# A change to a kernel

A Trainium2 kernel in raw Bass. Each change is traced through the code before it is run; then its result is given, and at the end why.

## The inputs

From the reference program:

~~~python
D_MODEL = 1024
BATCH = 1
SEQ = 256
DEPTH = 1
HEAD_DIM = 64
DIFF_WIDTH = D_MODEL // 2
DIFF_V_DIM = 2 * HEAD_DIM
N_DIFF_HEADS = DIFF_WIDTH // DIFF_V_DIM
MOBA_WIDTH = D_MODEL - DIFF_WIDTH
N_MOBA_HEADS = MOBA_WIDTH // HEAD_DIM
MIX_WIDTH = DIFF_WIDTH + MOBA_WIDTH
DQ_COLS = N_DIFF_HEADS * 2 * HEAD_DIM
DK_COLS = N_DIFF_HEADS * 2 * HEAD_DIM
DV_COLS = N_DIFF_HEADS * DIFF_V_DIM
MQ_COLS = N_MOBA_HEADS * HEAD_DIM
MK_COLS = N_MOBA_HEADS * HEAD_DIM
MV_COLS = N_MOBA_HEADS * HEAD_DIM
IN_WIDTH = DQ_COLS + DK_COLS + DV_COLS + MQ_COLS + MK_COLS + MV_COLS
Q_BLOCK = 128
MOBA_Q_BLOCK = 64
MOBA_BLOCK = 256
MOBA_TOPK = 3
N_BUCKETS = 32
MAX_DISTANCE = 128
N_BIAS_HEADS = N_DIFF_HEADS + N_MOBA_HEADS
N_GROUPS = 4
EXPERTS_PER_GROUP = 8
N_EXPERTS = N_GROUPS * EXPERTS_PER_GROUP
EXPERT_TOPK = 2
EXPERT_FF = D_MODEL // 2
EPS = 1e-6
NEG = -1e30
kernel_name = "hymba_diff_moba_hmoe_block"
_drawn_inputs = setup_inputs
def setup_inputs(seed: int = 0) -> dict:
    key = jax.random.key(seed)
    ks = jax.random.split(key, 24)
    f32 = jnp.float32
    nrm = lambda k, shape, s: jax.random.normal(k, shape, f32) * s
    gain = lambda k, shape: 1.0 + 0.05 * jax.random.normal(k, shape, f32)
    d = D_MODEL
    return {
        "x": nrm(ks[0], (BATCH, SEQ, d), 1.0),
        "c": nrm(ks[1], (BATCH, d), 1.0),
        "w_ada": nrm(ks[2], (DEPTH, d, 6 * d), 0.5 * d ** -0.5),
        "b_ada": nrm(ks[3], (DEPTH, 6 * d), 0.01),
        "pre_mix_gain": gain(ks[4], (DEPTH, d)),
        "post_mix_gain": gain(ks[5], (DEPTH, d)),
        "pre_ffn_gain": gain(ks[6], (DEPTH, d)),
        "post_ffn_gain": gain(ks[7], (DEPTH, d)),
        "w_in": nrm(ks[8], (DEPTH, d, IN_WIDTH), d ** -0.5),
        "lambda_q1": nrm(ks[9], (DEPTH, HEAD_DIM), 0.1),
        "lambda_k1": nrm(ks[10], (DEPTH, HEAD_DIM), 0.1),
        "lambda_q2": nrm(ks[11], (DEPTH, HEAD_DIM), 0.1),
        "lambda_k2": nrm(ks[12], (DEPTH, HEAD_DIM), 0.1),
        "diff_head_gain": gain(ks[13], (DEPTH, DIFF_V_DIM)),
        "w_out": nrm(ks[14], (DEPTH, MIX_WIDTH, d), MIX_WIDTH ** -0.5),
        "rel_bias": nrm(ks[15], (N_BUCKETS, N_BIAS_HEADS), 0.5),
        "w_group": nrm(ks[16], (DEPTH, d, N_GROUPS), d ** -0.5),
        "b_group": nrm(ks[17], (DEPTH, N_GROUPS), 0.01),
        "w_expert": nrm(ks[18], (DEPTH, d, N_EXPERTS), d ** -0.5),
        "b_expert": nrm(ks[19], (DEPTH, N_EXPERTS), 0.01),
        "w_gate": nrm(ks[20], (DEPTH, N_EXPERTS, d, EXPERT_FF), d ** -0.5),
        "w_up": nrm(ks[21], (DEPTH, N_EXPERTS, d, EXPERT_FF), d ** -0.5),
        "w_down": nrm(ks[22], (DEPTH, N_EXPERTS, EXPERT_FF, d), EXPERT_FF ** -0.5),
    }
def setup_inputs(seed=0):
    import zlib
    import numpy as np
    out = dict(_drawn_inputs(seed))
    spreads = {}
    factors = {'post_ffn_gain': 4.15,
     'lambda_q1': 8.0,
     'lambda_k1': 2.767,
     'b_group': 3.262,
     'b_expert': 2.959}
    for name, (base, spread) in spreads.items():
        noise = np.random.default_rng([zlib.crc32(name.encode()), seed]).standard_normal(out[name].shape)
        drawn = base * np.exp(spread * noise) if base else spread * noise
        out[name] = jnp.asarray(drawn.astype(out[name].dtype))
    for name, factor in factors.items():
        out[name] = (out[name] * factor).astype(out[name].dtype)
    return out
~~~

## The kernel

This version passes the check below. Parts that the changes do not touch are left out, as marked.

~~~python
import math
from contextlib import ExitStack
import concourse.bass as bass
from concourse import mybir
P = 128
SEQ, D = 256, 1024
TT = SEQ // P
DC = D // P
HEAD = 64
N_DIFF, N_MOBA = 4, 8
N_BIAS = N_DIFF + N_MOBA
PAIRS = N_DIFF + N_MOBA // 2
# ... lines 13 to 15 left out
FF = D // 2
# ... lines 17 to 19 left out
UW = 2048
RING = 12
AHEAD = 2
IN_FLIGHT = 3
HALF = 512
UPE = 6
UPT = 2 * UPE
SLOTS = 64
PASSES = SEQ // SLOTS
TURNS = N_EXPERTS // 2
# ... lines 30 to 43 left out
UNITS = prologue_units()
BASE = len(UNITS)
UNIT_AT = {u: n for n, u in enumerate(UNITS)}
ADA_ORDER = [u for u in UNITS if u[0] == "ada"]
def slot_of(n):
    return n % RING
# ... lines 50 to 65 left out
def build(nc, x, c, w_ada, b_ada, pre_mix_gain, post_mix_gain, pre_ffn_gain, post_ffn_gain, w_in,
# ... lines 67 to 69 left out
    ALU, ACT, AX = mybir.AluOpType, mybir.ActivationFunctionType, mybir.AxisListType
    ctx = ExitStack()
    with ctx:
        def sb(name, shape, dt=f32, at=ctx):
            return at.enter_context(nc.sbuf_tensor(name, shape, dt))
        def sem(name):
            return ctx.enter_context(nc.semaphore(name))
        W = [sb(f"W{slot}", [P, UW]) for slot in range(RING)]
        X = sb("X", [P, TT, D])
        Hn = sb("Hn", [P, TT, D])
        G2 = sb("G2", [P, D])
        ident = sb("ident", [P, P])
        ones = sb("ones", [P, P])
        ident16 = sb("ident16", [P, P], bf16)
        slot_no = sb("slot_no", [P, 2 * TT * SLOTS])
        num32 = sb("num32", [P, TT, N_EXPERTS])
        gcols = sb("gcols", [P, DC])
# ... lines 87 to 92 stand in the diff
        wr = sb("wr", [P, DC, N_GROUPS + N_EXPERTS])
        brow = sb("brow", [1, N_GROUPS + N_EXPERTS])
        LE = N_EXPERTS + 1
        PG = sb("PG", [P, LE, 4, TT])
        posm = PG[:, :, 0, :].rearrange("p e t -> p t e")
        def gates(part):
            return PG[:, 0:N_EXPERTS, 1 + part, :].rearrange("p e t -> p t e")
        cur = sb("cur", [P, 2, 2, TT])
        cur16 = sb("cur16", [P, 2, 2, 3, TT], bf16)
        gate16 = sb("gate16", [P, TT, N_EXPERTS], bf16)
# ... lines 103 to 109 left out
        toe = sb("toe", [P, N_BIAS, SEQ], at=early)
        S = sb("S", [P, 2, 2, 3 * P], at=early)
        PT = sb("PT", [P, 2, 3 * P], at=early)
        tabT = sb("tabT", [N_BIAS, N_BUCKETS], at=early)
        line = sb("line", [N_BIAS, 3 * P], at=early)
        gain = sb("gain", [P, 3, D], at=early)
        before = gain[:, 0, 0:P]
        qkT = sb("qkT", [P, 16, SEQ], at=early)
        hT = sb("hT", [P, DC, SEQ], at=early)
        MOD = sb("MOD", [P, 6 * D], at=early)
# ... lines 120 to 125 stand in the diff
        V = [sb(f"V{n}", [P, UW]) for n in range(len(SPARES))]
        H3 = sb("H3", [P, 3, TT, D], bf16)
        GU = sb("GU", [P, 2 * FF])
        XT = sb("XT", [P, DC, 2 * SLOTS])
        SG = sb("SG", [P, FC, 2 * SLOTS])
        HT = sb("HT", [P, FC, 2 * SLOTS])
        YH = sb("YH", [P, D], f32r)
        YL = sb("YL", [P, D], f32r)
        OH = sb("OH", [P, 2, TT, 2 * SLOTS], bf16)
        ST = sb("ST", [P, 2, SEQ], f32r)
        gcol = sb("gcol", [P, 2])
        junk = W[0][:, 0:D]
        PS = ctx.enter_context(nc.psum_tensor("PS", [P, 8, 512], f32))
        OUT = PS[:, 0:4, :].rearrange("p (t n) f -> p t (n f)", t=TT)
        ACC = PS[:, 4:8, :].rearrange("p (t n) f -> p t (n f)", t=TT)
# ... lines 141 to 147 stand in the diff
            sem(n) for n in ("c_mm", "gain_mm", "gcol_ready", "scale_mm", "scale_ready", "shift_mm", "shift_ready", "hT_act", "hT_dve"))
        xT_mm = sem("xT_mm")
        x_in = [sem(f"x_in{t}") for t in range(TT)]
        c_in, ada_b_in, ada_b_rest, pre_gain_in, gain_in, tab_in, lam_in = (
            sem(n) for n in ("c_in", "ada_b_in", "ada_b_rest", "pre_gain_in", "gain_in", "tab_in", "lam_in"))
        router_in, hgain_in, line_out, toe_in = (sem(n) for n in ("router_in", "hgain_in", "line_out", "toe_in"))
        mod_zero, rest_zero, consts, table_set, pool_step = (sem(n) for n in ("mod_zero", "rest_zero", "consts", "table_set", "pool_step"))
        c_silu, mod_mm, mod_row = (sem(n) for n in ("c_silu", "mod_mm", "mod_row"))
        stat_sq, stat_std, stat_inv = sem("stat_sq"), sem("stat_std"), sem("stat_inv")
        h_ready, hT_mm, hT_ready = sem("h_ready"), sem("hT_mm"), sem("hT_ready")
        proj_ready, lam_sum, lam_exp, lam_ready = (sem(n) for n in ("proj_ready", "lam_sum", "lam_exp", "lam_ready"))
        score_mm, score_read, negmax, exp_ready, prob_ready = (sem(n) for n in ("score_mm", "score_read", "negmax", "exp_ready", "prob_ready"))
        pt_mm, pt_ready, pv_mm, y_ready = (sem(n) for n in ("pt_mm", "pt_ready", "pv_mm", "y_ready"))
        sq_mm, rms_ready, inv_rms, diag_ready, rms_mm, ydiff_ready = (
            sem(n) for n in ("sq_mm", "rms_ready", "inv_rms", "diag_ready", "rms_mm", "ydiff_ready"))
        out_mm, x2_ready, logit_mm, dve_step = (sem(n) for n in ("out_mm", "x2_ready", "logit_mm", "dve_step"))
        group_sub, group_exp, pair_sub, pair_exp = (sem(n) for n in ("group_sub", "group_exp", "pair_sub", "pair_exp"))
        gate_turned = sem("gate_turned")
        out_half, y_sq, y_sum, h_half = sem("out_half"), sem("y_sq"), sem("y_sum"), sem("h_half")
        first_onehot, gates_ready, pg_filled = (sem(n) for n in ("first_onehot", "gates_ready", "pg_filled"))
        routed, pos_mm, placed = (sem(n) for n in ("routed", "pos_mm", "placed"))
        unit_used = [sem("even_used"), sem("odd_used")]
        onehot_ready, prep_mm, gather_mm, scatT_ready, xt_act, xt_dve = (
            sem(n) for n in ("onehot_ready", "prep_mm", "gather_mm", "scatT_ready", "xt_act", "xt_dve"))
        gu_read, gt_mm, silu_ready, hid_ready = (sem(n) for n in ("gu_read", "gt_mm", "silu_ready", "hid_ready"))
        zero_ready, part_ready, rest_ready, h3_ready = (
            sem(n) for n in ("zero_ready", "part_ready", "rest_ready", "h3_ready"))
        yh_ready, yl_ready, scat_mm = sem("yh_ready"), sem("yl_ready"), sem("scat_mm")
        gu_half, yh_half, yl_half = sem("gu_half"), sem("yh_half"), sem("yl_half")
        down_half = [sem("even_down_half"), sem("odd_down_half")]
        cur_ready, pass_shift, final_row, stored = sem("cur_ready"), sem("pass_shift"), sem("final_row"), sem("stored")
        final_scaled = sem("final_scaled")
        gained, warm = sem("gained"), sem("warm")
        block = ctx.enter_context(nc.Block())
        def projection_bank(b, half):
            return 4 + half if b == 1 else half
        def value_bank(g):
# ... lines 185 to 192 stand in the diff
                two(i)
            two(LAST_TWO)
        def spread_columns(v):
            return v.rearrange("p e (t o) -> p t e o", o=1).to_broadcast([P, TT, 2, SLOTS])
        def most_tokens(eng):
            eng.wait_ge(placed, 1)
            return eng.value_load(maxcnt[0:1, 0:1], min_val=0, max_val=SEQ)
        def more_passes(eng, most, one_pass, p=1):
            with eng.If(most > SLOTS * p):
# ... lines 202 to 219 left out
        def unit_at(i, odd, v, p):
            return V[SPARES.index(v)] if is_spare(i, odd, v, p) else W[slot_of(BASE + v)]
        def unit_arrived(eng, i, odd, v, p):
# ... lines 223 to 226 left out
            eng.wait_ge(unit_in[slot_of(BASE + v)], i * 32 + 16 * fills)
# ... lines 228 to 233 left out
                v = w.rearrange("l e (h p k) f -> h (l e) p (k f)", p=P, h=2)[u % 2]
            else:
                v = w_down.rearrange("l e (h p k) f -> h (l e) p (k f)", p=P, h=2)[u - 4]
            return v[bass.ds(e, 1)].rearrange("a p f -> (a p) f")
        @block.sync
        def _(sp):
            def load(n, source):
                k = source.shape[1]
                sp.dma_start(W[slot_of(n)][:].rearrange("p (k f) -> p k f", k=k), source).then_inc(unit_in[slot_of(n)], 16)
# ... lines 243 to 257 stand in the diff
                    sp.wait_ge(unit_in[slot_of(n - IN_FLIGHT)], 16 * uses_of(n - IN_FLIGHT))
                elif n >= AHEAD:
                    sp.wait_ge(unit_in[n - AHEAD], 16)
                if kind == "first":
                    at = a * D + b // 2 * HALF
                    rows = w_ada[0].rearrange("(k p) n -> p k n", p=P)[:, 4 * (b % 2):4 * (b % 2) + 4, at:at + HALF]
                    for pair, landed in ((0, first_in[n]), (1, unit_in[n])):
                        sp.dma_start(W[n][:, 2 * pair * HALF:2 * (pair + 1) * HALF].rearrange("p (k f) -> p k f", k=2),
                                     rows[:, 2 * pair:2 * pair + 2, :]).then_inc(landed, 16)
                elif kind == "ada":
                    load(n, w_ada[0, b * P:(b + 1) * P, a * UW:(a + 1) * UW].rearrange("p (k f) -> p k f", k=1))
                elif kind == "win":
# ... lines 270 to 272 left out
            def fetch(v, e, into, landed):
                sp.dma_start(into[:], unit_source(e, v // 2)).then_inc(landed, 16)
            def stream(p):
                first = TURNS * UPE * p
                for v in range(UPT):
                    if p == 0 and v in SPARES:
                        sp.wait_ge(pt_mm, PAIRS)
                        if v > SPARES[1]:
                            sp.wait_ge(pv_mm, PAIRS)
                            sp.wait_ge(gained, 2)
# ... lines 283 to 286 left out
                    else:
                        sp.wait_ge(unit_used[v % 2], first - UPE + v // 2 + 1)
                    fetch(v, v % 2, W[slot_of(BASE + v)], unit_in[slot_of(BASE + v)])
                if p == 0:
# ... lines 291 to 293 left out
                    for v in range(UPT):
                        if v not in SPARES:
                            sp.wait_ge(unit_used[v % 2], v // 2 + 1)
                            fetch(v, 2 + v % 2, W[slot_of(BASE + v)], unit_in[slot_of(BASE + v)])
                with sp.Fori(2 if p == 0 else 1, TURNS) as i:
                    for v in range(UPT):
                        sp.wait_ge(unit_used[v % 2], i * UPE + (first + v // 2 + 1 - UPE))
# ... lines 301 to 304 left out
            for part in range(2 * TT):
                t, cols = part // 2, slice(part % 2 * 512, part % 2 * 512 + 512)
                sp.wait_ge(final_row, part + 1)
                sp.dma_start(out_v[:, t, cols], Hn[:, t, cols]).then_inc(stored, 16)
            sp.wait_ge(stored, 16 * 2 * TT)
        @block.gpsimd
        def _(pool):
            def on_all(row, n):
                return bass.AP(row.tensor, row.offset, [[0, P], [1, n]])
            nc.gpsimd.memset(ones[:], 1.0).then_inc(pool_step, 1)
            nc.gpsimd.memset(epsb[:], EPS).then_inc(consts, 1)
            pool.wait_ge(pool_step, 1)
            nc.gpsimd.affine_select(out=ident[:], in_=ones[:], compare_op=ALU.is_equal, fill=0.0, base=0,
                                    pattern=[[-1, P]], channel_multiplier=1).then_inc(consts, 1)
            nc.gpsimd.affine_select(out=before, in_=ones[:], compare_op=ALU.is_gt, fill=0.0, base=0,
                                    pattern=[[1, P]], channel_multiplier=-1).then_inc(consts, 1)
            nc.gpsimd.iota(slot_no[:], pattern=[[0, 2 * TT], [1, SLOTS]], base=0, channel_multiplier=0,
                           allow_small_or_imprecise_dtypes=True).then_inc(consts, 1)
            nc.gpsimd.iota(num32[:], pattern=[[0, TT], [1, N_EXPERTS]], base=-64, channel_multiplier=0,
                           allow_small_or_imprecise_dtypes=True).then_inc(consts, 1)
            nc.gpsimd.memset(S[:, 0, 0, 0:2 * P], 0.0).then_inc(bank_zero, 1)
            nc.gpsimd.memset(MOD[:, 2 * D:], 0.0).then_inc(rest_zero, 1)
# ... lines 327 to 330 left out
            for lo, hi, b in spread:
                nc.gpsimd.tensor_scalar(line[:, P - 1 + lo:P + hi], ones[0:N_BIAS, 0:1].to_broadcast([N_BIAS, hi - lo + 1]),
                                        tabT[:, b:b + 1], None, ALU.mult).then_inc(table_set, 1)
# ... lines 334 to 336 left out
            pool.wait_ge(unit_in[slot_of(UNIT_AT["win", 2, 1])], 16 * uses_of(UNIT_AT["win", 2, 1]))
            pool.dma_start(toe[:], bass.AP(line_dram.tensor, 0, [[1, P], [3 * P, N_BIAS], [1, SEQ]])).then_inc(toe_in, 16)
            pool.wait_ge(unit_in[slot_of(UNIT_AT["win", 5, 1])], 16 * uses_of(UNIT_AT["win", 5, 1]))
            with nc.allow_non_contiguous_dma(reason="router columns"):
                pool.dma_start(gain[:, 1, :], on_all(post_mix_gain, D)).then_inc(gain_in, 16)
                pool.dma_start(gain[:, 2, :], on_all(pre_ffn_gain, D)).then_inc(gain_in, 16)
                pool.dma_start(G2[:], on_all(post_ffn_gain, D)).then_inc(gain_in, 16)
# ... lines 344 to 347 left out
            pool.wait_ge(consts, 2)
            nc.gpsimd.tensor_copy(ident16[:], ident[:]).then_inc(consts, 1)
            nc.gpsimd.tensor_copy(before16[:], before).then_inc(consts, 1)
            nc.gpsimd.tensor_copy(ones16[:], ones[:]).then_inc(consts, 1)
# ... lines 352 to 356 left out
            nc.gpsimd.tensor_tensor(diag, ident[:].rearrange("p (o q) -> p o q", o=1).to_broadcast([P, n, P]),
                                    st[:, 56:56 + n].rearrange("p (n o) -> p n o", o=1).to_broadcast([P, n, P]),
                                    ALU.mult).then_inc(diag_ready, 1)
            pool.wait_ge(gain_in, 48)
            pool.wait_ge(mod_row, 1)
            nc.gpsimd.tensor_tensor(MOD[:, 2 * D:3 * D], MOD[:, 2 * D:3 * D], gain[:, 1, :], ALU.mult).then_inc(gained, 1)
            pool.wait_ge(mod_row, 3)
            nc.gpsimd.tensor_tensor(MOD[:, 4 * D:5 * D], MOD[:, 4 * D:5 * D], gain[:, 2, :], ALU.mult).then_inc(gained, 1)
            pool.wait_ge(mod_row, 4)
            nc.gpsimd.tensor_tensor(G2[:], G2[:], MOD[:, 5 * D:], ALU.mult).then_inc(gained, 1)
            def column(turn, buf):
                nc.gpsimd.tensor_copy(cur[:, buf, :, :], PG[:, bass.ds(turn * 2, 2), 0, :]).then_inc(cur_ready, 1)
# ... lines 369 to 379 left out
            def one_pass(p):
                at = TURNS * p
# ... lines 382 to 386 left out
                else:
                    pool.wait_ge(pass_shift, p)
                    pool.wait_ge(prep_mm, TURNS * p)
                    pool.wait_ge(cur_ready, at)
                    column(0, 0)
                    prepare(0, 0, at + 1, TURNS * p)
                prepare(1, 1, at + 2, TURNS * p + 1)
                with pool.Fori(1, LAST_TWO) as i:
                    for odd in (0, 1):
                        n = turns_before(i, odd, p)
                        pool.wait_ge(prep_mm, n - 1)
                        prepare(i * 2 + odd, odd, i * 2 + (odd + 1 + at), n)
                for odd in (0, 1):
                    n = turns_before(LAST_TWO, odd, p)
                    pool.wait_ge(prep_mm, n - 1)
                    prepare(2 * LAST_TWO + odd, odd, 2 * LAST_TWO + odd + 1 + at, n)
            all_passes(pool, one_pass)
        @block.scalar
        def _(act):
            def broadcast(row, n):
                return bass.AP(row.tensor, row.offset, [[0, P], [1, n]])
            with nc.allow_non_contiguous_dma(reason="small columns"):
                act.dma_start(cR, c.rearrange("b (k p) -> (b k) p", p=P)).then_inc(c_in, 16)
# ... lines 410 to 418 stand in the diff
                act.dma_start(MOD[0:1, 2 * D:], b_ada[:, 2 * D:]).then_inc(ada_b_rest, 16)
                act.wait_ge(gain_mm, 1)
                nc.scalar.copy(gcols[:], PS[:, 1, 0:DC]).then_inc(gcol_ready, 1)
            def root_mean(n, source, squares):
                nc.scalar.activation(squares, source, ACT.Square, accum_out=st[:, n:n + 1]).then_inc(stat_sq, 1)
                act.wait_ge(stat_sq, n + 1)
                nc.scalar.activation(st[:, n:n + 1], st[:, n:n + 1], ACT.Sqrt, bias=epsb[:], scale=1.0 / D).then_inc(stat_std, 1)
            act.wait_ge(consts, 1)
            nc.scalar.activation(st[:, 14:15], epsb[:], ACT.Sqrt).then_inc(warm, 1)
            for t in range(TT):
                act.wait_ge(x_in[t], 16)
                root_mean(t, X[:, t, :], Hn[:, t, :])
# ... lines 431 to 441 stand in the diff
                                         bias=shcol[:, k:k + 1], scale=scol[:, k:k + 1]).then_inc(hT_act, 1)
            def projection(half):
                b, h = half // 2, half % 2
                act.wait_ge(win_used, half + 1)
                bank = PS[:, projection_bank(b, h), :]
                if b in (2, 5):
                    nc.scalar.copy(Hn[:, h, (b // 3) * 512:(b // 3) * 512 + 512], bank).then_inc(proj_ready, 1)
                else:
                    chunk = {0: 0, 1: 4, 3: 8, 4: 12}[b] + 2 * h
                    bank = bank.rearrange("p (s t) -> p s t", t=SEQ)
                    nc.scalar.mul(qkT[:, chunk:chunk + 2, :], bank,
                                  HEAD ** -0.5 if b in (0, 3) else 1.0).then_inc(proj_ready, 1)
            def exps(g):
                act.wait_ge(negmax, 2 * (g + 1))
                for m in range(2):
                    for t, cols in ((0, slice(0, P)), (1, slice(P, 3 * P))):
                        col = 16 + 8 * (g % 2) + 2 * t + m
                        nc.scalar.activation(S[:, g % 2, m, cols], S[:, g % 2, m, cols], ACT.Exp,
                                             bias=st[:, col:col + 1],
                                             accum_out=st[:, col + 4:col + 5]).then_inc(exp_ready, 1)
            def transposed(g):
# ... lines 463 to 466 left out
                nc.scalar.copy(PT[:, 0:maps, :], PS[:, 4:4 + maps, 0:3 * P]).then_inc(pt_ready, 1)
            def outputs(g):
                act.wait_ge(pv_mm, g + 1)
                y = PS[:, value_bank(g), 0:SEQ]
                nc.scalar.copy(qkT[:, output_chunk(g), :], y).then_inc(y_ready, 1)
# ... lines 472 to 498 left out
            def mod_row_copy(part):
                act.wait_ge(mod_mm, part - 1)
                into = MOD[:, part * D:(part + 1) * D]
                if part == 4:
                    nc.scalar.activation(into, PS[:, 0:2, :].rearrange("p b f -> p (b f)"), ACT.Identity,
                                         bias=ones[:, 0:1]).then_inc(mod_row, 1)
                else:
                    nc.scalar.copy(into, PS[:, 0:2, :].rearrange("p b f -> p (b f)")).then_inc(mod_row, 1)
# ... lines 507 to 564 left out
            def one_pass(p):
# ... lines 566 to 571 left out
                def tokens(n):
                    act.wait_ge(gather_mm, n * 2 + 1)
                    nc.scalar.copy(XT[:, 0:4, :], PS[:, 2, :].rearrange("p (k s) -> p k s", k=4)).then_inc(xt_act, 1)
                def gate_half(n):
                    both_used(act, n * UPE + 2)
                    nc.scalar.copy(GU[:, 0:FF], PS[:, 0, :]).then_inc(gu_half, 1)
                def up_half(n):
                    both_used(act, n * UPE + 4)
                    nc.scalar.copy(GU[:, FF:2 * FF], PS[:, 1, :]).then_inc(gu_read, 1)
# ... lines 581 to 587 left out
                def silu(n):
                    act.wait_ge(gate_turned, n + 1)
                    nc.scalar.activation(SG[:].rearrange("p k s -> p (k s)"), PS[:, 0, :], ACT.Silu).then_inc(silu_ready, 1)
                def slots(n, buf, used, bank=0):
# ... lines 592 to 594 left out
                    nc.scalar.copy(ST[:, buf, :], PS[:, bank, :].bitcast(bf16)[:, 0:SEQ]).then_inc(scatT_ready, 1)
                    for which in (0, 1):
                        rows = slice(which * SLOTS, (which + 1) * SLOTS)
                        nc.scalar.copy(gcol[rows, buf:buf + 1], PS[rows, bank, SEQ + which:SEQ + which + 1]).then_inc(scatT_ready, 1)
# ... lines 599 to 614 left out
                end = TURNS * (p + 1)
                up_half(end - 1)
                nc.scalar.activation(st[:, 14:15], epsb[:], ACT.Sqrt).then_inc(warm, 1)
                last_output(0, UPE * end)
                last_output(1, UPE * end)
                if p:
                    act.wait_ge(scat_mm, end)
# ... lines 622 to 629 left out
        def _(dve):
            steps = [0]
            def link(ins):
                steps[0] += 1
                ins.then_inc(dve_step, 1)
                dve.wait_ge(dve_step, steps[0])
            def ada(n):
                _, a, k = ADA_ORDER[n]
                at = UNIT_AT[ADA_ORDER[n]]
                dve.wait_ge(unit_in[slot_of(at)], 16 * uses_of(at))
                if n:
                    dve.wait_ge(ada_used, n)
# ... lines 642 to 689 stand in the diff
            link(nc.vector.tensor_tensor(lams[:, 0:2, :], lams[:, 0:2, :], lams[:, 2:4, :], ALU.mult))
            nc.vector.tensor_reduce(st[:, 8:10], lams[:, 0:2, :], AX.X, ALU.add).then_inc(lam_sum, 1)
            ada(2)
            dve.wait_ge(lam_exp, 1)
            link(nc.vector.tensor_tensor(st[:, 12:13], st[:, 11:12], st[:, 10:11], ALU.subtract))
            link(nc.vector.tensor_scalar(st[:, 13:14], st[:, 12:13], -LAMBDA_INIT, None, ALU.add))
            dve.wait_ge(hgain_in, 16)
            link(nc.vector.tensor_scalar(hgain[:], hgain[:], 1.0 - LAMBDA_INIT, None, ALU.mult))
            dve.wait_ge(toe_in, 16)
            def scores(g):
# ... lines 700 to 703 left out
                for t, cols, j in ((0, slice(0, P), slice(P - 1, None, -1)), (1, slice(P, 3 * P), slice(2 * P - 1, None, -1))):
                    if g < N_DIFF:
                        bias = toe[:, g:g + 1, j].to_broadcast([P, 2, cols.stop - cols.start])
# ... lines 707 to 709 left out
                    nc.vector.tensor_tensor(S[:, g % 2, :, cols], PS[:, 2:4, cols], bias, ALU.add).then_inc(score_read, 1)
                for t, cols in ((0, slice(0, P)), (1, slice(P, 3 * P))):
                    dve.wait_ge(score_read, 2 * g + 1 + t)
                    nc.vector.tensor_reduce(st[:, s0 + 2 * t:s0 + 2 * t + 2], S[:, g % 2, :, cols], AX.X, ALU.max,
                                            negate=True).then_inc(negmax, 1)
            def probabilities(g):
# ... lines 716 to 722 left out
                for t, cols in ((0, slice(0, P)), (1, slice(P, 3 * P))):
# ... lines 724 to 733 left out
                    if g < N_DIFF:
                        nc.vector.tensor_tensor(S[:, g % 2, 0, cols], S[:, g % 2, 0, cols], S[:, g % 2, 1, cols],
                                                ALU.add).then_inc(prob_ready, 2)
# ... lines 737 to 746 left out
            def scale_diff(half):
                dve.wait_ge(rms_mm, half + 1)
                yd = qkT[:, 2 * half:2 * half + 2, :].rearrange("p h t -> p (h t)")
                nc.vector.scalar_tensor_tensor(yd, yd, hgain[:], PS[:, 7, :], ALU.mult, ALU.mult).then_inc(ydiff_ready, 1)
# ... lines 751 to 757 left out
            nc.vector.scalar_tensor_tensor(X[:, 0, :], Hn[:, 0, :], st[:, 50:51], X[:, 0, :], ALU.mult, ALU.add).then_inc(x2_ready, 1)
# ... lines 759 to 762 left out
            nc.vector.scalar_tensor_tensor(Hn[:, 0, :], Hn[:, 0, :], st[:, 51:52], MOD[:, 3 * D:4 * D],
                                           ALU.mult, ALU.add).then_inc(h_ready, 1)
# ... lines 765 to 846 left out
            def gate_parts():
# ... lines 848 to 858 left out
                for part in range(3):
# ... lines 860 to 863 left out
                    else:
                        nc.vector.tensor_copy(gates(part), R[3]).then_inc(gates_ready, 1)
            def one_pass(p):
                if p:
                    dve.wait_ge(scat_mm, TURNS * p)
                    dve.wait_ge(onehot_ready, ONEHOTS * TURNS * p)
                    nc.vector.tensor_scalar(PG[:, :, 0, :], PG[:, :, 0, :], -float(SLOTS), None, ALU.add).then_inc(pass_shift, 1)
                def output_low(buf, done):
                    dve.wait_ge(yh_ready, done)
                    nc.vector.scalar_tensor_tensor(YL[:], PS[:, 2:4, :].rearrange("p b f -> p (b f)"), gcol[:, buf:buf + 1],
                                                   YH[:].bitcast(f32), ALU.mult, ALU.subtract).then_inc(yl_ready, 1)
                def last_output(half, done):
# ... lines 876 to 878 left out
                    else:
                        dve.wait_ge(yh_ready, done)
                    nc.vector.scalar_tensor_tensor(YL[:, cols], PS[:, 2 + half, :], gcol[:, 1:2], YH[:, cols].bitcast(f32),
                                                   ALU.mult, ALU.subtract).then_inc(yl_ready if half else yl_half, 1)
# ... lines 883 to 887 left out
                def hidden(n):
                    dve.wait_ge(silu_ready, n + 1)
                    dve.wait_ge(gt_mm, n + 1)
                    nc.vector.tensor_tensor(HT[:].rearrange("p k s -> p (k s)"), SG[:].rearrange("p k s -> p (k s)"),
                                            PS[:, 1, :], ALU.mult).then_inc(hid_ready, 1)
# ... lines 893 to 914 left out
            nc.vector.tensor_tensor(Hn[:, 1, :], ACC[:, 1, :], G2[:], ALU.mult).then_inc(final_scaled, 1)
            dve.wait_ge(stat_sq, 7)
            link(nc.vector.tensor_tensor(Hn[:, 0, :], ACC[:, 0, :], G2[:], ALU.mult))
            dve.wait_ge(final_scaled, 1)
            for t in range(TT):
                inverse(6 + t)
                dve.wait_ge(stat_inv, 7 + t)
                for half in range(2):
                    cols = slice(half * 512, half * 512 + 512)
                    nc.vector.scalar_tensor_tensor(Hn[:, t, cols], Hn[:, t, cols], st[:, 54 + t:55 + t], X[:, t, cols],
                                                   ALU.mult, ALU.add).then_inc(final_row, 1)
        @block.tensor
        def _(pe):
            def arrived(unit):
                at = UNIT_AT[unit]
                pe.wait_ge(unit_in[slot_of(at)], 16 * uses_of(at))
            pe.wait_ge(consts, 5)
            def sum_rows(parts, first_bank):
                for b, part in enumerate(parts):
                    last = nc.tensor.matmul(PS[:, first_bank + b, :], ones[:], part, start=True, stop=True)
                last.then_inc(mod_mm, 1)
            def mod_parts(a):
                return [MOD[:, a * D + 512 * b:a * D + 512 * b + 512] for b in range(2)]
            def column(out, rows, gate):
                pe.wait_ge(gate, 16)
                return nc.tensor.matmul(out, rows, ident[0:DC, 0:DC], start=True, stop=True)
            column(PS[:, 0, 0:DC], cR, c_in).then_inc(c_mm, 1)
            column(PS[:, 1, 0:DC], gainR, pre_gain_in).then_inc(gain_mm, 1)
            def transpose_h(t, before_h, bank):
                pe.wait_ge(h_ready, before_h + t + 1)
                for half in range(2):
                    for k in range(4):
# ... lines 947 to 989 stand in the diff
                        last = nc.tensor.matmul(PS[:, projection_bank(b, s // 2), (s % 2) * SEQ:(s % 2 + 1) * SEQ], w[:, c0:c0 + P], hT[:, k, :],
# ... lines 991 to 997 stand in the diff
                    for k in range(4 * half, 4 * half + 4):
# ... lines 999 to 1005 stand in the diff
            clear(1)
# ... lines 1007 to 1016 stand in the diff
                arrived(("win", b, 0))
                arrived(("win", b, 1))
                if b >= 2:
                    pe.wait_ge(proj_ready, 2 * (b - (2 if b == 2 else 1)) + half + 1)
                w = [W[slot_of(UNIT_AT["win", b, k // 4])][:, (k % 4) * 512:(k % 4 + 1) * 512] for k in range(DC)]
                bank = projection_bank(b, half)
                if b in (2, 5):
                    for k in range(DC):
                        last = nc.tensor.matmul(PS[:, bank, :], hT[:, k, half * P:(half + 1) * P], w[k],
                                                start=(k == 0), stop=(k == DC - 1))
                else:
                    for s in range(2):
                        c0 = (2 * half + s) * P
                        for k in range(DC):
                            last = nc.tensor.matmul(PS[:, bank, s * SEQ:(s + 1) * SEQ], w[k][:, c0:c0 + P], hT[:, k, :],
                                                    start=(k == 0), stop=(k == DC - 1))
                last.then_inc(win_used, 1)
            def last_values(half, rows):
                if rows[0] == 0:
# ... lines 1036 to 1038 left out
                for k in rows:
                    w = W[slot_of(UNIT_AT["win", 5, k // 4])][:, (k % 4) * 512:(k % 4 + 1) * 512]
                    last = nc.tensor.matmul(PS[:, projection_bank(5, half), :], hT[:, k, half * P:(half + 1) * P], w,
                                            start=(k == 0), stop=(k == DC - 1))
                if rows[-1] == DC - 1:
                    last.then_inc(win_used, 1)
# ... lines 1045 to 1087 left out
            def sum_part(a):
                pe.wait_ge(ada_used, DC * (a // 2))
# ... lines 1090 to 1205 left out
            def one_pass(p):
                def gather(n, buf, turn):
# ... lines 1208 to 1215 left out
                    for k in range(DC):
                        first = k // 4 * FF + k % 4
# ... lines 1218 to 1224 left out
                def turn_over_half(up, done):
                    for k in range(FC):
                        first = up * FF + k // 2 * 2 * P + k % 2
# ... lines 1228 to 1258 left out
                def gate_up(n, i, odd):
# ... lines 1260 to 1263 left out
                    for u in range(4):
# ... lines 1265 to 1272 left out
                        for q in range(4):
                            k = 4 * (u % 2) + q
                            for which in (0, 1):
                                rows = halves_of(which)
# ... lines 1277 to 1281 left out
                def down(n, i, odd):
                    pe.wait_ge(hid_ready, n + 1)
                    for u in (4, 5):
                        for which in (0, 1):
                            unit_arrived(pe, i, odd, unit_of(u, which), p)
                        for q in range(4):
                            k = 2 * (u - 4) + q // 2
                            for which in (0, 1):
                                rows = halves_of(which)
# ... lines 1291 to 1295 left out
                def last_down(n):
                    pe.wait_ge(hid_ready, n + 1)
                    for u in (4, 5):
                        for which in (0, 1):
                            unit_arrived(pe, LAST_TWO, 1, unit_of(u, which), p)
                        for q in ((0, 1, 2, 3) if u == 4 else (0, 2, 1, 3)):
                            k = 2 * (u - 4) + q // 2
                            for which in (0, 1):
                                rows = halves_of(which)
# ... lines 1305 to 1343 left out
                end = TURNS * (p + 1)
# ... lines 1345 to 1368 left out
~~~

## The check

Each version is built for the chip and then run in the instruction-level simulator with its race detector on. The run must end, and the outputs must be finite and agree with the reference within bounds. A version can fail by a data race, a semaphore race, a deadlock, NaN or inf, wrong values, a read of memory that it has not written, or a refusal by the build. The simulator fills memory that was never written with NaN and refuses most reads of bytes that still belong to an earlier tile. The race detector takes semaphore waits and drains, with what follows from them, as order. Queue order serves between TensorE's matmuls and transposes, except in the row-tile case below; on another engine it does not order a compute instruction's write after an earlier compute instruction's read, whatever the distance. It also counts as data races, when nothing orders them, two engines on one PSUM bank and 32-partition quadrant, reads included; two matmuls from different row tiles of one tiling mode into one bank and quadrant; and two Pool instructions in which different Q7 cores both read or both write the same 16 partitions, the cores being counted from each operand's start partition. A wait on an engine's compute instruction covers its earlier compute instructions. Most reads of SBUF or PSUM bytes last written under another tensor's name are refused, padding included.

## Change 1, to the kernel above

~~~diff
--- before.py
+++ after.py
@@ -87,6 +87,7 @@
         scol = sb("scol", [P, DC])
         shcol = sb("shcol", [P, DC])
         cS = sb("cS", [P, DC])
+        pick = sb("pick", [P, 1])
         st = sb("st", [P, 64])
         epsb = sb("epsb", [P, 1])
         hgain = sb("hgain", [P, 1])
@@ -120,6 +121,7 @@
         cR, gainR = PT[0:DC, 1, 0:P], PT[0:DC, 1, P:2 * P]
         scaleR, shiftR = PT[0:DC, 1, 2 * P:3 * P], PT[0:DC, 0, 2 * P:3 * P]
         lams = PT[:, 0, 0:4 * HEAD].rearrange("p (n d) -> p n d", n=4)
+        cS32 = S[:, 1, 1, 0:DC * 32].rearrange("p (k q) -> p k q", q=32)
         early.close()
         sq = MOD[:, 0:D]
         diag = MOD[:, D:2 * D].rearrange("p (n q) -> p n q", n=N_DIFF * TT)
@@ -141,7 +143,8 @@
         line_dram = nc.dram_tensor("line_dram", [N_BIAS, 3 * P], f32).ap()
         unit_in = [sem(f"unit_in{s}") for s in range(RING)]
         spare_in = {u: sem(f"spare_in{u}") for u in SPARES}
-        ada_used, first_used, win_used = sem("ada_used"), sem("first_used"), sem("win_used")
+        ada_used, rows_mm, win_used = sem("ada_used"), sem("rows_mm"), sem("win_used")
+        rows_act, rows_dve, pick_ready = sem("rows_act"), sem("rows_dve"), sem("pick_ready")
         first_in = {n: sem(f"first_in{n}") for n, unit in enumerate(UNITS) if unit[0] == "first"}
         bank_zero = sem("bank_zero")
         c_mm, gain_mm, gcol_ready, scale_mm, scale_ready, shift_mm, shift_ready, hT_act, hT_dve = (
@@ -185,8 +188,8 @@
             return 6 + g % 2 if g < N_DIFF else 6
         def output_chunk(g):
             return g if g < N_DIFF else 4 + g
-        ON_TENSOR = (2, 3, 6, 7)
-        FIRST_DONE = {(1, 0): 2, (1, 1): 4, (0, 0): 8, (0, 1): 13, (1, 2): 17, (1, 3): 21, (0, 2): 25, (0, 3): 30}
+        def rows_done(part, half):
+            return 4 * (2 * half + 2 - part)
         def by_twos(eng, two):
             two(0)
             with eng.Fori(1, LAST_TWO) as i:
@@ -243,15 +246,15 @@
             def wait_reader(n):
                 kind, a, b = UNITS[n]
                 if kind == "first":
-                    sp.wait_ge(first_used, FIRST_DONE[a, b])
-                    if a == 1:
-                        sp.wait_ge(scale_mm, b // 2 + 1)
+                    sp.wait_ge(rows_mm, rows_done(a, b // 2))
                 elif kind == "ada":
                     sp.wait_ge(ada_used, ADA_ORDER.index(UNITS[n]) + 1)
                 elif kind == "win":
                     sp.wait_ge(win_used, 2 * (a + 1))
                 else:
                     sp.wait_ge(out_mm, TT)
+            for t in range(TT):
+                sp.dma_start(X[:, t, :], x[0, t * P:(t + 1) * P, :]).then_inc(x_in[t], 16)
             for n, (kind, a, b) in enumerate(UNITS):
                 if n >= RING:
                     wait_reader(n - RING)
@@ -410,9 +413,8 @@
                 act.dma_start(gainR, pre_mix_gain.rearrange("b (k p) -> (b k) p", p=P)).then_inc(pre_gain_in, 16)
                 act.dma_start(scaleR, b_ada[:, D:2 * D].rearrange("b (k p) -> (b k) p", p=P)).then_inc(ada_b_in, 16)
                 act.dma_start(shiftR, b_ada[:, 0:D].rearrange("b (k p) -> (b k) p", p=P)).then_inc(ada_b_in, 16)
-                for t in range(TT):
-                    act.dma_start(X[:, t, :], x[0, t * P:(t + 1) * P, :]).then_inc(x_in[t], 16)
                 act.wait_ge(c_mm, 1)
+                nc.scalar.activation(cS32, PS[:, 0, 0:DC].rearrange("p (k q) -> p k q", q=1).to_broadcast([P, DC, 32]), ACT.Silu).then_inc(c_silu, 1)
                 nc.scalar.activation(cS[:], PS[:, 0, 0:DC], ACT.Silu).then_inc(c_silu, 1)
                 act.dma_start(tabT[:], rel_bias.rearrange("b h -> h b")).then_inc(tab_in, 16)
                 act.wait_ge(rest_zero, 1)
@@ -431,11 +433,17 @@
             for t in range(TT):
                 act.wait_ge(stat_inv, t + 1)
                 nc.scalar.mul(Hn[:, t, :], X[:, t, :], st[:, 48 + t:49 + t]).then_inc(h_ready, 1)
-            act.wait_ge(xT_mm, 2 * TT)
+            def rows_copy(part, half):
+                act.wait_ge(rows_mm, rows_done(part, half))
+                at = part * D + half * HALF
+                nc.scalar.copy(MOD[:, at:at + 2 * P], PS[:, 3 - part, 0:2 * P]).then_inc(rows_act, 1)
             for half in range(2):
+                rows_copy(1, half)
+                rows_copy(0, half)
                 act.wait_ge(scale_ready, half + 1)
-                act.wait_ge(shift_mm, 2 * half + 1)
+                act.wait_ge(shift_mm, half + 1)
                 nc.scalar.copy(shcol[:, 4 * half:4 * half + 2], PS[:, 3, 0:2]).then_inc(shift_ready, 1)
+                act.wait_ge(xT_mm, 2 * TT)
                 act.wait_ge(shift_ready, half + 1)
                 for k in (4 * half, 4 * half + 1):
                     nc.scalar.activation(hT[:, k, :], PS[:, 4 + k // 2, (k % 2) * SEQ:(k % 2 + 1) * SEQ], ACT.Identity,
@@ -642,48 +650,33 @@
                 m = MOD[:, a * UW:(a + 1) * UW]
                 nc.vector.scalar_tensor_tensor(m, W[slot_of(at)][:, :], cS[:, k:k + 1], m,
                                                ALU.mult, ALU.add).then_inc(ada_used, 1)
-            first_ops = [0]
-            def first(part, k, half, begin=0, end=HALF):
-                at = UNIT_AT["first", part, 2 * half + k // 4]
-                dve.wait_ge((unit_in if k % 4 > 1 else first_in)[at], 16)
-                if first_ops[0]:
-                    dve.wait_ge(first_used, first_ops[0])
-                m = MOD[:, part * D + half * HALF + begin:part * D + half * HALF + end]
-                w = W[slot_of(at)][:, k % 4 * HALF + begin:k % 4 * HALF + end]
-                first_ops[0] += 1
-                if k == 0:
-                    nc.vector.tensor_scalar(m, w, cS[:, k:k + 1], None, ALU.mult).then_inc(first_used, 1)
-                    return
-                nc.vector.scalar_tensor_tensor(m, w, cS[:, k:k + 1], m, ALU.mult, ALU.add).then_inc(first_used, 1)
-            dve.wait_ge(c_silu, 1)
+            dve.wait_ge(consts, 2)
+            nc.vector.tensor_reduce(pick[:], ident[:, 0:97:32], AX.X, ALU.add).then_inc(pick_ready, 1)
             def inverse(n):
                 dve.wait_ge(stat_std, n + 1)
                 nc.vector.reciprocal(st[:, 48 + n:49 + n], st[:, n:n + 1]).then_inc(stat_inv, 1)
+            def rows_copy(part, half):
+                dve.wait_ge(rows_mm, rows_done(part, half))
+                at = part * D + half * HALF + 2 * P
+                nc.vector.tensor_copy(MOD[:, at:at + 2 * P], PS[:, 3 - part, 2 * P:4 * P]).then_inc(rows_dve, 1)
+            inverse(0)
+            inverse(1)
             for half in range(2):
-                for k in range(DC):
-                    if half or k not in ON_TENSOR:
-                        first(1, k, half)
-                first(0, 0, half)
-                first(0, 1, half)
-                if half == 0:
-                    inverse(0)
-                    inverse(1)
-                first(0, 2, half)
+                rows_copy(1, half)
                 dve.wait_ge(scale_mm, half + 1)
                 dve.wait_ge(gcol_ready, 1)
                 four = slice(4 * half, 4 * half + 4)
                 nc.vector.scalar_tensor_tensor(scol[:, four], PS[:, 2, 0:4], 1.0, gcols[:, four], ALU.add, ALU.mult).then_inc(scale_ready, 1)
-                for k in range(3, DC - 1):
-                    first(0, k, half)
-                first(0, DC - 1, half, 0, HALF // 2)
-                first(0, DC - 1, half, HALF // 2, HALF)
+                rows_copy(0, half)
                 dve.wait_ge(xT_mm, 2 * TT)
-                dve.wait_ge(shift_mm, 2 * half + 2)
-                link(nc.vector.tensor_copy(shcol[:, 4 * half + 2:4 * half + 4], PS[:, 2, 0:2]))
+                dve.wait_ge(shift_mm, half + 1)
+                dve.wait_ge(scale_ready, half + 1)
+                link(nc.vector.tensor_copy(shcol[:, 4 * half + 2:4 * half + 4], PS[:, 3, 2:4]))
                 for k in (4 * half + 2, 4 * half + 3):
                     nc.vector.tensor_scalar(hT[:, k, :], PS[:, 4 + k // 2, (k % 2) * SEQ:(k % 2 + 1) * SEQ],
                                             scol[:, k:k + 1], shcol[:, k:k + 1], ALU.mult, ALU.add).then_inc(hT_dve, 1)
             dve.wait_ge(ada_b_rest, 16)
+            dve.wait_ge(c_silu, 2)
             for n in range(2):
                 ada(n)
             dve.wait_ge(lam_in, 64)
@@ -947,43 +940,41 @@
                         last = nc.tensor.transpose(PS[:, bank + 2 * t + half, k * P:(k + 1) * P],
                                                    Hn[:, t, (4 * half + k) * P:(4 * half + k + 1) * P], ident[:])
                     last.then_inc(hT_mm, 1)
-            def add_rows(out, part, k):
-                return nc.tensor.matmul(out, MOD[:, part * D + k * P:part * D + (k + 1) * P], ones[:, 0:1],
-                                        start=False, stop=True, skip_group_check=True)
-            def scale_columns(half):
-                if half == 0:
-                    pe.wait_ge(ada_b_in, 32)
-                nc.tensor.matmul(PS[:, 2, 0:4], scaleR, ident[0:DC, 4 * half:4 * half + 4], start=True, stop=True)
-                if half == 0:
-                    pe.wait_ge(c_silu, 1)
-                    for k in ON_TENSOR:
-                        at = UNIT_AT["first", 1, k // 4]
-                        pe.wait_ge(unit_in[at], 16)
-                        for col in range(4):
-                            nc.tensor.matmul(PS[:, 2, col:col + 1], W[at][:, k % 4 * HALF + col * P:k % 4 * HALF + (col + 1) * P], cS[:, k:k + 1],
-                                             start=False, stop=True, skip_group_check=True)
-                pe.wait_ge(first_used, FIRST_DONE[1, 2 * half + 1])
+            def keep_warm(n):
+                for i in range(n):
+                    nc.tensor.matmul(PS[:, 1, P:2 * P], ident[:], ident[:], start=True, stop=True)
+            def rows(part, half):
+                pe.wait_ge(c_silu, 1)
+                if half:
+                    pe.wait_ge(scale_ready if part else shift_ready, 1)
+                for k in range(DC):
+                    at = UNIT_AT["first", part, 2 * half + k // 4]
+                    pe.wait_ge((unit_in if k % 4 > 1 else first_in)[at], 16)
+                    q = slice(32 * (k % 4), 32 * (k % 4) + 32)
+                    last = nc.tensor.matmul(PS[q, 3 - part, :], cS32[:, k, :], W[at][:, k % 4 * HALF:(k % 4 + 1) * HALF],
+                                            start=(k < 4), stop=(k >= 4))
+                    if k >= 4:
+                        last.then_inc(rows_mm, 1)
+            def columns(part, half, biasR, done):
+                pe.wait_ge(ada_b_in, 32)
+                pe.wait_ge(pick_ready, 1)
+                count = 2 * half + 2 - part
+                pe.wait_ge(rows_act, count)
+                pe.wait_ge(rows_dve, count)
+                nc.tensor.matmul(PS[:, 3 - part, 0:4], biasR, ident[0:DC, 4 * half:4 * half + 4], start=True, stop=True)
                 for col in range(4):
-                    last = add_rows(PS[:, 2, col:col + 1], 1, 4 * half + col)
-                last.then_inc(scale_mm, 1)
-            def shift_columns(half):
-                pe.wait_ge(scale_ready, half + 1)
-                for chunk in range(2):
-                    at = 4 * half + 2 * chunk
-                    nc.tensor.matmul(PS[:, 3 - chunk, 0:2], shiftR, ident[0:DC, at:at + 2], start=True, stop=True)
-                for chunk in range(2):
-                    pe.wait_ge(first_used, FIRST_DONE[0, 2 * half + 1] - 1 + chunk)
-                    for col in range(2):
-                        last = add_rows(PS[:, 3 - chunk, col:col + 1], 0, 4 * half + 2 * chunk + col)
-                    last.then_inc(shift_mm, 1)
+                    at = part * D + half * HALF + col * P
+                    last = nc.tensor.matmul(PS[:, 3 - part, col:col + 1], MOD[:, at:at + P], pick[:],
+                                            start=False, stop=True, skip_group_check=True)
+                last.then_inc(done, 1)
             def clear(bank):
                 zero = S[:, 0, 0, 0:2 * P].bitcast(bf16)
                 nc.tensor.matmul(PS[:, bank, :], zero[:, 0:P], zero, start=True, stop=True)
-            def half_projection(b, upper, slices):
+            def half_projection(b, upper, slices, ks=None):
                 arrived(("win", b, upper))
                 w = W[slot_of(UNIT_AT["win", b, upper])]
                 for s in slices:
-                    for k in range(4 * upper, 4 * upper + 4):
+                    for k in (range(4 * upper, 4 * upper + 4) if ks is None else ks):
                         if s == 0 and k % 2 == 0:
                             pe.wait_ge(hT_dve if k % 4 else hT_act, 2 * upper + 2)
                         c0 = (k % 4) * 512 + s * P
@@ -991,7 +982,7 @@
                                                 start=False, stop=True, skip_group_check=True)
                     if upper and s % 2:
                         last.then_inc(win_used, 1)
-            scale_columns(0)
+            keep_warm(8)
             for t in range(TT):
                 pe.wait_ge(h_ready, t + 1)
                 for half in range(2):
@@ -999,7 +990,13 @@
                         last = nc.tensor.transpose(PS[:, 4 + k // 2, (k % 2) * SEQ + t * P:(k % 2) * SEQ + (t + 1) * P],
                                                    Hn[:, t, k * P:(k + 1) * P], ident[:])
                     last.then_inc(xT_mm, 1)
-            shift_columns(0)
+            rows(1, 0)
+            keep_warm(3)
+            columns(1, 0, scaleR, scale_mm)
+            keep_warm(8)
+            rows(0, 0)
+            keep_warm(2)
+            columns(0, 0, shiftR, shift_mm)
             pe.wait_ge(bank_zero, 1)
             pe.wait_ge(gcol_ready, 1)
             clear(0)
@@ -1007,10 +1004,15 @@
             half_projection(0, 0, range(4))
             clear(4)
             clear(5)
-            scale_columns(1)
-            half_projection(1, 0, range(3))
-            shift_columns(1)
-            half_projection(1, 0, [3])
+            half_projection(1, 0, [0])
+            rows(1, 1)
+            half_projection(1, 0, [1])
+            columns(1, 1, scaleR, scale_mm)
+            half_projection(1, 0, [2])
+            rows(0, 1)
+            half_projection(1, 0, [3], (0, 1))
+            columns(0, 1, shiftR, shift_mm)
+            half_projection(1, 0, [3], (2, 3))
             half_projection(0, 1, range(4))
             half_projection(1, 1, range(4))
             def projection(b, half):
~~~

### Trace

1. The hunks, in order.
- New SBUF tensor `pick`, [P, 1] fp32.
- New view `cS32` on `S[:, 1, 1, 0:256]`, shape [P, 8, 32].
- `first_used` goes; `rows_mm`, `rows_act`, `rows_dve`, `pick_ready` arrive.
- `rows_done(part, half) = 4 * (2 * half + 2 - part)` replaces `FIRST_DONE`.
- SP: `wait_reader` waits on `rows_mm`; the `X` loads move to SP.
- ACT: a second Silu writes `cS32` from bank 0; `c_silu` now ends at 2.
- ACT: `rows_copy` reads `PS[:, 3 - part, 0:256]` into `MOD`; the waits on `shift_mm` and `xT_mm` change.
- DVE: `first` goes; `pick` is built; `rows_copy` reads `PS[:, 3 - part, 256:512]`; the `shcol` copy moves from bank 2 to `PS[:, 3, 2:4]`; waits on `scale_ready` and `c_silu` are added.
- PE: `keep_warm` (bank 1), `rows` and `columns` (banks 2 and 3); `half_projection` gains `ks`.
- PE: call order for halves 0 and 1.

2. The counts of `rows_mm`. Each `rows` call increments for k = 4..7, four times. PE order is `rows(1, 0)`, `rows(0, 0)`, `rows(1, 1)`, `rows(0, 1)`, giving 4, 8, 12, 16. `rows_done(1,0)` = 4, `(0,0)` = 8, `(1,1)` = 12, `(0,1)` = 16. These match. `wait_reader` for unit ("first", a, b) waits `rows_done(a, b // 2)`, and `rows` reads unit `2 * half + k // 4`, so b // 2 equals half. The slot is refilled only after its last matmul.

3. The start of the kernel. `cS32` is written by ACT after `act.wait_ge(c_mm, 1)` and lives under the name `S`. `rows` reads it after `pe.wait_ge(c_silu, 1)`; the `cS32` Silu is issued first on ACT and carries the first increment. `ada` reads `cS` after the new `dve.wait_ge(c_silu, 2)`. `S[:, 0, 0, 0:256]`, zeroed by Pool, is a different region. `pick` sums `ident` columns 0, 32, 64, 96 after `consts >= 2`, which is the `ident` select; it is 1 on partitions 0, 32, 64, 96. `columns` waits `pick_ready`. Every new read here has a writer ahead of it.

4. `keep_warm(8)` writes `PS[:, 1, 128:256]`. Its neighbour before it on PE is `column(PS[:, 1, 0:DC], gainR, ...)`, which increments `gain_mm`. ACT then runs `act.wait_ge(gain_mm, 1)` and `nc.scalar.copy(gcols[:], PS[:, 1, 0:DC]).then_inc(gcol_ready, 1)`, a read of bank 1 on all four quadrants. Does PE wait for that read? `keep_warm` holds no wait. The only PE wait on `gcol_ready` is after `columns(0, 0, ...)`. Nothing printed puts the ACT read after the eight matmuls either: ACT's waits are `c_mm`, `rest_zero` and `gain_mm`, none incremented by `keep_warm`. The removed `scale_columns(0)` wrote bank 2 at this point, never bank 1. The Trainium skill, PSUM — Partial Sum Buffer, states that a TensorE write and a ScalarE read on one bank and quadrant collide even at different columns. So the `gcols` copy and `keep_warm(8)` form an unordered pair on bank 1. There is also the older `column(PS[:, 1, ...])` against the new matmuls, which are both TensorE; the first contracts over 8 rows and the second over 128, so these are different tiling modes and not the row-tile case the check names.

5. The later `keep_warm` calls. `keep_warm(3)` and the second `keep_warm(8)` follow `pe.wait_ge(h_ready, t + 1)`. `h_ready` comes from ACT muls issued after the `gcols` copy, and a wait on an engine's compute instruction covers its earlier compute instructions. Those calls are therefore ordered after the read of bank 1; only the first call is exposed.

6. `rows(1, 0)`. For k = 0..7, q is partitions 0:32, 32:64, 64:96, 96:128, then again. `cS32[:, k, :]` is [128, 32], the moving operand is [128, 512], the output is `PS[q, 2, :]`, one bank. All are row tile 0 with column tiles 0, 32, 64, 96. `start=(k < 4)` clears each quadrant once, and k = 4..7 accumulate on it. Each quadrant holds the sum of chunks k and k + 4. The flags agree with the quadrant-wide zero region.

7. `rows_copy(1, 0)` on both engines. ACT: `act.wait_ge(rows_mm, 4)`, then it copies `PS[:, 2, 0:256]`. DVE: `dve.wait_ge(rows_mm, 4)`, then it copies `PS[:, 2, 256:512]`. Both read bank 2 on all 128 partitions. Is either ordered after the other? ACT does not wait on `rows_dve`; its earlier waits on DVE are `stat_inv` 1 and 2, incremented by `inverse(0)` and `inverse(1)`, which come before DVE's `rows_copy`. DVE does not wait on `rows_act`; its earlier wait on ACT is `stat_std`, from before the copy. Both are released by the same value 4. The check counts two engines on one bank and quadrant as a race, reads included, and the same PSUM page records the collision for a ScalarE read with a VectorE read at disjoint columns. The pair is unordered on every schedule.

8. The remaining trips repeat it. At `rows_mm` = 8 both engines read bank 3, at 12 bank 2, at 16 bank 3. At 8, ACT's `rows_copy(0, 0)` precedes its `scale_ready` wait, so no DVE order reaches it. A further pair sits on bank 3: ACT's `shcol` copy of `PS[:, 3, 0:2]` and DVE's copy of `PS[:, 3, 2:4]` both follow `shift_mm >= half + 1`. DVE's extra wait is `scale_ready`, its own increment, and it has no wait on `shift_ready`. Before the change these two copies read banks 3 and 2 separately.

9. `rows(0, 1)` overwrites bank 3 after `pe.wait_ge(shift_ready, 1)`, which covers ACT's copy. DVE's copy of `PS[:, 3, 2:4]` is covered by `pe.wait_ge(hT_dve, 2)` in `half_projection(0, 0, ...)` at k = 2, since those tensor_scalar ops follow the `link`. `rows(1, 1)` waits `scale_ready >= 1` for the DVE read of bank 2. `columns` waits `rows_act` and `rows_dve` at counts 1, 2, 3, 4, which match the copy order on both engines.

10. Progress. ACT half 0: `rows_copy(0, 0)` needs `rows_mm` 8; PE reaches it after `columns(1, 0)`, which needs only count 1 from each copier. DVE half 1's `rows_copy(1, 1)` follows its `hT` work for half 0, which needs `shift_mm` 1 and `xT_mm` 4, both earlier on PE. No cycle shows. The stop flags in `rows` close each quadrant's group, and `columns` starts a new one. Values: the product with `pick` adds the four quadrant rows onto the bias column, which gives the full sum over eight chunks.

11. Weighing. The arithmetic, counts and operand shapes hold up, and `pick` adds 4 bytes per partition. Three kinds of unordered PSUM access remain. The earliest in program order is `keep_warm(8)` against the `gcols` copy on bank 1. The ACT and DVE `rows_copy` pair on bank 2 at `rows_mm` = 4 has no ordering line on any schedule, and the `shcol` pair on bank 3 comes after it. All belong to the same class. The forecast is a data race, a PSUM bank conflict reported on bank 1 or, failing that, on bank 2.

Verdict before the run: it fails with a data race (chance of passing: 4 in 100).

### Result

The version failed with a data race.

~~~text
PsumBankConflict: PSUM bank conflict (core 0): Activation READ(PS) and the earlier PE WRITE(PS) both use PSUM bank 1, partitions 0-31, and nothing orders them: the earlier instruction is PE instruction #10 and engine Activation is only synchronized with PE instructions through #2.
Prior Instruction I-2779 :  PE Matmult out=[dt.float32@PS_set+640:[[4096, 128], [1, 128]]] in=[dt.float32@ident_set:[[128, 128], [1, 128]], dt.float32@ident_set:[[128, 128], [1, 128]]] start_tensor_calc=True stop_tensor_calc=True tile_size=(128, 128) tile_position=(0, 0) 
Current Instruction I-1124 : ACT TensorCopy wait:S[gain_mm]>=1 out=[dt.float32@gcols_set:[[8, 128], [1, 8]]] in=[dt.float32@PS_set+512:[[4096, 128], [1, 8]]]  update:S[gcol_ready]++1
~~~

## Trying a fix

Step 4 found it: PE #10, I-2779, is a `keep_warm(8)` matmul on bank 1, and I-1124 is the `gcols` copy, synchronized only through PE #2. Steps 7 and 8 name the same slip between `rows_copy` pairs and `shcol` copies, also mended.

~~~diff
--- before.py
+++ after.py
@@ -658,4 +658,5 @@
             def rows_copy(part, half):
                 dve.wait_ge(rows_mm, rows_done(part, half))
+                dve.wait_ge(rows_act, 2 * half + 2 - part)
                 at = part * D + half * HALF + 2 * P
                 nc.vector.tensor_copy(MOD[:, at:at + 2 * P], PS[:, 3 - part, 2 * P:4 * P]).then_inc(rows_dve, 1)
@@ -672,4 +673,5 @@
                 dve.wait_ge(shift_mm, half + 1)
                 dve.wait_ge(scale_ready, half + 1)
+                dve.wait_ge(shift_ready, half + 1)
                 link(nc.vector.tensor_copy(shcol[:, 4 * half + 2:4 * half + 4], PS[:, 3, 2:4]))
                 for k in (4 * half + 2, 4 * half + 3):
@@ -983,4 +985,5 @@
                     if upper and s % 2:
                         last.then_inc(win_used, 1)
+            pe.wait_ge(gcol_ready, 1)
             keep_warm(8)
             for t in range(TT):
~~~

PE now starts warming after the bank 1 read; DVE reads each row bank and each shift column after ACT. The counts 1 to 4 follow ACT's order, and ACT needs no later DVE step first, so no cycle appears. Remaining risk lies in the four quadrant groups opened in one bank, the reuse of `MOD` and `S` in left-out lines, and a fault hidden so far. A pass is likely. Chance of passing: 83 in 100.

The patched version passed the check.

The run confirms that the three added waits together let the kernel pass; no hunk was tested alone, and the patched version was not run on a chip. By the code it is a cure: each wait orders one kind of unordered PSUM access, and the design of the change is kept. It gives up the overlap of `keep_warm(8)` with the `gcols` copy, and that of ACT's and DVE's reads of one bank.

## Why change 1 failed

The deciding rule, from the check and the message: two engines on one bank and quadrant need an order, whatever the columns. Before the change, the next printed write to bank 1 was `clear(1)`, behind `pe.wait_ge(gcol_ready, 1)`. The two `shcol` copies read banks 3 and 2.

A chip would be harmed if the accesses overlap (not run): the Trainium skill, PSUM — Partial Sum Buffer, reports a collision error and mostly wrong read data.

The trace in hindsight. The forecast of the trace was right. Step 4 decided it, and step 11 ranked that pair first; the result settles "bank 1 or, failing that, on bank 2" for bank 1.

Step 8's "no DVE order reaches it" is too wide: `rows_mm >= 8` follows `columns(1, 0, ...)`, which waits `rows_dve >= 1`, so DVE's copy of bank 2 is ordered before ACT's `rows_copy(0, 0)`. DVE's copy of bank 3 is not, so that pair stays unordered.

The counts 4, 8, 12, 16 recount correctly. The races of steps 7 and 8 were never reported by a run, since the check stopped earlier; the patched version orders both. Step 6's column tiles and start flags stand unchanged in the patched version, which passed. Step 3's "`consts >= 2`, which is the `ident` select" rests on Pool issue order, and step 6 relies on the builder deriving tile positions from the output's start partition.

To carry over. When a change adds matmuls into a PSUM bank, filler matmuls whose output is never read included, list every ScalarE or VectorE access to that bank and quadrant and find the semaphore that orders each pair; disjoint columns do not separate them. Do the same for two engines that share the reads of one bank.
